# A change to a kernel

A Trainium2 kernel in raw Bass. Each change is traced through the code before it is run; then its result is given, and at the end why.

## The inputs

From the reference program:

~~~python
D_MODEL = 2048
BATCH = 1
SEQ = 256
DEPTH = 1
CTX_LEN = 256
GRID_W = 64
MIX_WIDTH = D_MODEL
MLSTM_HEAD_DIM = 128
MLSTM_HEADS = (MIX_WIDTH // 2) // MLSTM_HEAD_DIM
MLSTM_WIDTH = MLSTM_HEADS * MLSTM_HEAD_DIM
MLSTM_CHUNK = 128
DIFF_V_DIM = 128
DIFF_QK_DIM = DIFF_V_DIM // 2
DIFF_HEADS = (MIX_WIDTH - MLSTM_WIDTH) // DIFF_V_DIM
DIFF_WIDTH = DIFF_HEADS * DIFF_V_DIM
ROPE_FREQS = DIFF_QK_DIM // 4
ROPE_BASE = 10000.0
Q_BLOCK = 128
D_FF = 5632
CONV_W = 3
N_MOD = 6
EPS = 1e-6
OFF_MQ = 0
OFF_MK = MLSTM_WIDTH
OFF_MV = 2 * MLSTM_WIDTH
OFF_MO = 3 * MLSTM_WIDTH
OFF_MG = 4 * MLSTM_WIDTH
OFF_DQ = OFF_MG + 4 * MLSTM_HEADS
OFF_DK = OFF_DQ + DIFF_HEADS * 2 * DIFF_QK_DIM
OFF_DV = OFF_DK + DIFF_HEADS * 2 * DIFF_QK_DIM
IN_COLS = OFF_DV + DIFF_WIDTH
DEPTH_2 = 2
ROPE_THETA = 10000.0
GQA_HEADS = 8
GQA_KV_HEADS = 2
GQA_GROUP = GQA_HEADS // GQA_KV_HEADS
GQA_HEAD_DIM = 128
GQA_WIDTH = GQA_HEADS * GQA_HEAD_DIM
MLA_HEADS = 8
MLA_NOPE_DIM = 128
MLA_ROPE_DIM = 64
def setup_inputs(seed=0):
    out = dict(first_inputs(seed))
    for name, value in second_inputs(seed + 1).items():
        if name != "x":
            out[name + "_2"] = value
    return out
def setup_inputs(seed=0):
    import zlib
    import numpy as np
    out = dict(_drawn_inputs(seed))
    spreads = {}
    factors = {'g_pre_mix': 4.003,
     'g_post_mix': 3.4,
     'conv_qk_b': 8.0,
     'g_mlstm': 6.493,
     'lambda_q1': 8.0,
     'lambda_k1': 2.952,
     'lambda_q2': 2.944,
     'g_diff': 4.935,
     'g_pre_ffn': 2.818,
     'g_post_ffn': 3.78,
     'conv_ffn_b': 7.447,
     'ctx_2': 4.299,
     'b_ada_2': 8.0,
     'norm_g_2': 8.0,
     'q_gain_2': 8.0,
     'k_gain_2': 8.0,
     'cq_gain_2': 8.0,
     'ckv_gain_2': 8.0,
     'w_uq_2': 3.735,
     'final_g_2': 2.911}
    for name, (base, spread) in spreads.items():
        noise = np.random.default_rng([zlib.crc32(name.encode()), seed]).standard_normal(out[name].shape)
        drawn = base * np.exp(spread * noise) if base else spread * noise
        out[name] = __import__('jax').numpy.asarray(drawn.astype(out[name].dtype))
    for name, factor in factors.items():
        out[name] = (out[name] * factor).astype(out[name].dtype)
    return out
~~~

## The kernel

This version passes the check below. Parts that the changes do not touch are left out, as marked.

~~~python
import math
from contextlib import ExitStack
import numpy as np
import concourse.bass as bass
from concourse import mybir
F32 = mybir.dt.float32
F32R = mybir.dt.float32r
I32 = mybir.dt.int32
ACT = mybir.ActivationFunctionType
ALU = mybir.AluOpType
AX_X = mybir.AxisListType.X
P = 128
D = 2048
KT = D // P
LAT_TILES = (0, 1)
ALL_TILES = (0, 1, 2, 3)
CTX_TILES = (2, 3)
TOK = 4 * P
HEADS = 8
HD = 128
# ... lines 21 to 36 left out
C_IDENT, C_TRIU, C_TRIL = 0, 128, 256
# ... lines 38 to 44 left out
def host_constants():
# ... lines 46 to 49 left out
    lat, ctx = np.float32([1, 1, 0, 0, 1]), np.float32([0, 0, 1, 1, 1])
# ... lines 51 to 76 left out
    def __init__(self, kind, w, ktiles, col, width, tiles, lhs, act, dve, pe=None, pool=None, store=None):
        self.kind, self.w, self.ktiles, self.col, self.width = kind, w, ktiles, col, width
        self.tiles, self.lhs = tiles, lhs
# ... lines 80 to 135 left out
def build(nc, A):
    ctx = ExitStack()
    with ctx:
        def sem(name):
            return ctx.enter_context(nc.semaphore(name))
        BASE = 16512
        KB = 1024
# ... lines 143 to 147 left out
        def place(name, shape, at, dt=F32):
            return nc.alloc_sbuf_tensor_at(name, shape, dt, offset=at)
        bank = ctx.enter_context(nc.psum_tensor("bank", [P, 8 * 512], F32))
        banks = [bank[:, 512 * i:512 * i + 512] for i in range(8)]
# ... lines 152 to 168 left out
        ident = cst[:, C_IDENT:C_IDENT + P]
# ... lines 170 to 221 left out
        lat_lo = sem("lat_lo")
# ... lines 223 to 239 left out
        norm_split = sem("norm_split")
        t_pe = sem("t_pe")
        t_act = sem("t_act")
        t_dve = sem("t_dve")
        t_pool = sem("t_pool")
        a_prep = sem("a_prep")
# ... lines 246 to 251 stand in the diff
        a_exp = sem("a_exp")
        a_probs = sem("a_probs")
        a_tr = sem("a_tr")
        a_trcopy = sem("a_trcopy")
        a_pv = sem("a_pv")
        a_out = sem("a_out")
# ... lines 258 to 268 left out
        g_stored = [sem(f"g_stored{i}") for i in range(2)]
# ... lines 270 to 275 left out
        x_spill = nc.dram_tensor("x_spill", [2 * P, D], F32, kind="Internal").ap()
# ... lines 277 to 281 left out
        def stage(early=None, ready=None, fill=0, **engines):
            stage_count[0] += 1
            program.append(("stage", (early, ready, fill), engines))
# ... lines 285 to 375 left out
        def head_norms(dve, parts, stats, scratch, after=None):
# ... lines 377 to 503 left out
        stage(early={"act": s0_act_loads}, pool=s0_pool, pe=s0_pe, act=s0_act, dve=s0_dve)
# ... lines 505 to 521 left out
                    def act(e, g, i=i):
                        if i >= 2:
                            e.wait_ge(mod_out, i - 1)
                        e.activation(mrow[i % 2][0:4, :], banks[g.bank][0:4, :], ACT.Copy).then_inc(row_ready, 1)
# ... lines 526 to 534 left out
                    def dve(e, g, i=i, vec=vec, q=q):
                        e.wait_ge(mod_out, i + 1)
                        e.tensor_copy(modv[:, vec, 4 * q:4 * q + 4, :],
                                      banks[g.bank + 1][:, 8 * (i % 2):8 * (i % 2) + 8].rearrange("p (k c) -> p k c", c=2)
                                      ).then_inc(mod_evac_dve, 1)
# ... lines 540 to 545 left out
        def sum_groups(w, b, pair, blk, vec=None, both=0, row=None, gain=None):
            out = []
            for half in range(D // FMA_W):
# ... lines 549 to 555 left out
                turned = max(acc_used[a] for a in mine)
# ... lines 557 to 644 left out
        fill = {}
        n_seen = {"k": KT, "sq": 1, "res": 0}
# ... lines 647 to 651 left out
        def norm_join(group0, X, nt, z, tmp, hi, lo, gain, v_shift, v_scale, pre, late):
            kb = n_seen["k"]
# ... lines 654 to 659 left out
                def dve(e):
                    if q >= 2:
                        e.wait_ge(norm_tr, kb + 2 * q - 2)
                    for t in range(nt):
                        last = e.tensor_scalar(z[:, q % 2, t, :], X[:, t, 2 * P * q:2 * P * q + 2 * P], tiny[:, 56 + t:57 + t], None, ALU.mult)
                    last.then_inc(norm_rows, 1)
# ... lines 666 to 735 left out
            def pe(e, bank):
                e.wait_ge(lat_lo, n - 1)
                for t in range(len(tiles)):
                    mm = e.transpose(bank[:, P * t:P * t + P], X[:, t, P * k:P * k + P], ident)
                mm.then_inc(lat_tr, 1)
            def act(e, bank):
                e.wait_ge(lat_tr, n)
                e.activation(hi[:, k, 0:w], bank[:, 0:w], ACT.Copy, scale=vecT[:, scale + k:scale + k + 1]).then_inc(lat_hi, 1)
            def dve(e, bank):
                e.wait_ge(lat_hi, n)
                e.scalar_tensor_tensor(lo[:, k, 0:w], bank[:, 0:w], vecT[:, scale + k:scale + k + 1],
                                       hi[:, k, 0:w].bitcast(F32), ALU.mult, ALU.subtract).then_inc(lat_lo, 1)
# ... lines 748 to 750 left out
            def pe(e, bank):
                e.wait_ge(lat_lo, n - 1)
                for t in range(4):
                    mm = e.transpose(bank[:, P * t:P * t + P], X[:, t, :], ident)
                mm.then_inc(lat_tr, 1)
            def act(e, bank):
                e.wait_ge(lat_tr, n)
                e.activation(hi[:, :], bank[:, :], ACT.Copy).then_inc(lat_hi, 1)
            def dve(e, bank):
                e.wait_ge(lat_hi, n)
                e.tensor_tensor(lo[:, :], bank[:, :], hi[:, :].bitcast(F32), ALU.subtract).then_inc(lat_lo, 1)
            return pe, act, dve
        def turn_join(group0, X, tiles, hi, lo, order, held=0, more=None):
# ... lines 764 to 781 left out
                def act(e):
                    for i in (2 * q, 2 * q + 1):
                        e.wait_ge(cat_tr, base + i + 1)
                        e.activation(hi[:, 2 * order[q] + i % 2, 0:w], banks[b0 + i % 4][:, 0:w], ACT.Copy).then_inc(cat_hi_done, 1)
                return act
            def lo_dve(q):
                def dve(e):
                    for i in (2 * q, 2 * q + 1):
                        k = 2 * order[q] + i % 2
                        e.wait_ge(cat_hi_done, base + i + 1)
                        e.tensor_tensor(lo[:, k, 0:w], banks[b0 + i % 4][:, 0:w], hi[:, k, 0:w].bitcast(F32),
                                        ALU.subtract).then_inc(cat_lo_done, 1)
# ... lines 794 to 806 left out
            def turned(e):
# ... lines 808 to 810 left out
            def act(e, g):
                for j, t in enumerate(g.tiles):
                    if j % 2 == 0:
                        last = e.activation(dst(t), banks[g.bank + j][:, 0:g.width], func)
                last.then_inc(evac_act, 1)
            return act
        def dve_copies(dst):
            def dve(e, g):
                for j, t in enumerate(g.tiles):
                    if j % 2 == 1:
                        last = e.tensor_copy(dst(t), banks[g.bank + j][:, 0:g.width])
                last.then_inc(evac_dve, 1)
# ... lines 823 to 826 left out
            def act(e, g):
                for j, t in enumerate(g.tiles):
                    last = e.activation(dst(t), banks[g.bank + j][:, 0:g.width], ACT.Copy)
                last.then_inc(evac_act, 1)
            def dve(e, g):
                e.sem_inc(evac_dve, 1)
            return Group("A", w, ktiles, col, width, tiles, lhs, act, dve)
        a_items, a_heads, a_kheads = [0], [0], [0]
        def attention(nheads, qtiles, key_tiles, comps, scale, q_of, k_of, v_of, out_of, bufs, group=1, pool=None, extra={}, ahead=0, probs_free=None):
            qT, kT, Pb, PT = bufs
            nq, nk = len(qtiles), len(key_tiles)
            items = [(h, n) for h in range(nheads) for n in range(nq)]
            N = len(items)
            ib, hb, kb = a_items[0], a_heads[0], a_kheads[0]
# ... lines 841 to 844 left out
            keys = nk * P
# ... lines 846 to 849 left out
            if C == 2:
                q_bank, k_bank, scores_banks, turned, products = banks[7], banks[1], ((2, 3), (4, 5)), (0, 0), (6, 6)
            else:
                q_bank, k_bank, scores_banks, turned, products = banks[0], banks[1], ((2,), (3,)), (4, 5), (6, 7)
            lag = 3 - C
            def pe_prep(e, h):
                g = hb + h
                if new_k(h):
                    if h > 0:
                        e.wait_ge(a_kcopy, kidx(h))
                    for n, t in enumerate(key_tiles):
                        e.transpose(k_bank[:, P * n:P * n + P], k_of(h, t), ident)
                if h > 0:
                    e.wait_ge(a_qcopy, g)
                for n, t in enumerate(qtiles):
                    mm = e.transpose(q_bank[:, P * n:P * n + P], q_of(h, t), ident)
                mm.then_inc(a_prep, 1)
            def sbank(i, c):
                return banks[scores_banks[i % 2][c]]
            def pe_scores(e, i):
                h, n = items[i]
                gi = ib + i
                e.wait_ge(a_kcopy, kidx(h) + 1)
                e.wait_ge(a_qcopy, hb + h + 1)
                if i >= 2:
                    e.wait_ge(a_exp, gi - 1)
# ... lines 876 to 880 left out
                mm.then_inc(a_scores, 1)
            def pe_turn(e, i):
                gi = ib + i
                e.wait_ge(a_exp if C == 1 else a_probs, gi + 1)
# ... lines 885 to 889 left out
            def pe_pv(e, i):
# ... lines 891 to 893 left out
                if i >= lag:
                    e.wait_ge(a_out, gi - lag + 1)
# ... lines 896 to 899 left out
            def pe(e):
                for s in range(-3, N + 1):
                    if s in extra:
                        e.wait_ge(a_kcopy, kidx(items[min(s + 2, N - 1)][0]) + 1)
# ... lines 904 to 912 left out
            def act_kcopy(e, h):
                e.wait_ge(a_prep, hb + h + 1)
                if h >= 2 * group:
                    e.wait_ge(a_scores, ib + (h - group) * nq)
                e.activation(kT[:, kidx(h) % 2, 0:keys], k_bank[:, 0:keys], ACT.Copy).then_inc(a_kcopy, 1)
            def act_exp(e, i):
                gi = ib + i
                e.wait_ge(a_max, gi + 1)
                if i == 0 and probs_free is not None:
                    e.wait_ge(*probs_free)
# ... lines 923 to 927 left out
                last.then_inc(a_exp, 1)
            def stat(i, c, what, n=1):
                o = 72 + (i % 4) * 4 * C + what * C + c
                return tiny[:, o:o + n]
            def act_trcopy(e, i):
# ... lines 933 to 936 left out
                e.activation(PT[:, i % 2, 0:keys], banks[turned[i % 2]][:, 0:keys], ACT.Copy).then_inc(a_trcopy, 1)
# ... lines 938 to 950 left out
            def dve_qcopy(e, h):
                e.wait_ge(a_prep, hb + h + 1)
                if h >= 2:
                    e.wait_ge(a_scores, ib + (h - 1) * nq)
                last = e.tensor_scalar(qT[:, h % 2, 0:nq * P], q_bank[:, 0:nq * P], scale, None, ALU.mult)
                last.then_inc(a_qcopy, 1)
            def dve_max(e, i):
                e.wait_ge(a_scores, ib + i + 1)
                if i >= 4:
                    e.wait_ge(a_out, ib + i - 3)
# ... lines 961 to 963 left out
            def dve_probs(e, i):
                e.wait_ge(a_exp, ib + i + 1)
                if C == 1:
                    e.reciprocal(stat(i, 0, 2), stat(i, 0, 1)).then_inc(a_probs, 1)
# ... lines 968 to 970 left out
                e.scalar_tensor_tensor(Pb[:, i % 2, 0, 0:keys], Pb[:, i % 2, 1, 0:keys], stat(i, 0, 3),
                                       Pb[:, i % 2, 0, 0:keys], ALU.mult, ALU.add).then_inc(a_probs, 1)
            def dve_out(e, i):
                h, n = items[i]
                e.wait_ge(a_pv, ib + i + 1)
                e.wait_ge(a_probs, ib + i + 1)
                o = out_of(h, qtiles[n])
                e.tensor_scalar(o, banks[products[i % 2]][:, 0:P], stat(i, 0, 2), None, ALU.mult).then_inc(a_out, 1)
            def dve(e):
                for s in range(-3, N + 1):
                    if 0 <= s + 3 < N and items[s + 3][1] == 0:
                        dve_qcopy(e, items[s + 3][0])
                    if s in extra:
                        extra[s][2](e, k_bank)
                    if 0 <= s + 2 < N:
                        dve_max(e, s + 2)
                    if 0 <= s + 1 < N:
                        dve_probs(e, s + 1)
                    if 0 <= s - 1 < N:
                        dve_out(e, s - 1)
                    for n in range(ahead):
                        if s == N - 2 * (ahead - n) + 1:
# ... lines 993 to 1044 stand in the diff
                    e.wait_ge(a_trcopy, ib + i - 1)
                for j in range(len(span_of(i)[0])):
                    mm = e.transpose(banks[turned[i % 2]][:, P * j:P * j + P], Pb[:, i % 2, P * j:P * j + P], ident)
                mm.then_inc(a_tr, 1)
            def pe_pv(e, i):
                tiles = span_of(i)[0]
                e.wait_ge(a_trcopy, ib + i + 1)
                if i >= 2:
                    e.wait_ge(a_out, ib + i - 1)
                for j, t in enumerate(tiles):
                    mm = e.matmul(banks[products[i % 2]][:, 0:P], PT[:, i % 2, P * j:P * j + P], v_of(items[i][0], t),
# ... lines 1056 to 1064 stand in the diff
                        pe_turn(e, s)
                    if 0 <= s - 1 < N:
                        pe_pv(e, s - 1)
            def stat(i, what):
                o = 72 + 4 * (i % 4) + what
                return tiny[:, o:o + 1]
# ... lines 1071 to 1076 stand in the diff
                             bias=stat(i, 0), accum_out=stat(i, 1)).then_inc(a_exp, 1)
            def act_trcopy(e, i):
                keys = span_of(i)[2]
                e.wait_ge(a_tr, ib + i + 1)
                if i >= 2:
# ... lines 1082 to 1094 stand in the diff
                    e.wait_ge(a_out, ib + i - 3)
                e.reduce_max(stat(i, 0), banks[score_banks[i % 2]][:, 0:span_of(i)[2]], AX_X, negate=True).then_inc(a_max, 1)
            def dve_sums(e, i):
                e.wait_ge(a_exp, ib + i + 1)
# ... lines 1099 to 1121 stand in the diff
        mods = mod_groups(w_mod, b_mod, 0, [(0, 0), (1, 1)])
        w_ada, b_ada = A["w_ada_2"], A["b_ada_2"]
        sums_mix = sum_groups(w_mod, b_mod, 0, 2, row=0, gain=A["g_post_mix"][0])
        rows_mix = n_rows[0]
        sums_ffn = sum_groups(w_mod, b_mod, 0, 3, vec=3) + sum_groups(w_mod, b_mod, 0, 4, vec=4)
        sums_post = sum_groups(w_mod, b_mod, 0, 5, row=1, gain=A["g_post_ffn"][0])
        rows_ffn = n_rows[0]
# ... lines 1129 to 1134 left out
        hT_hi = place("b1_hT_hi", [P, KT, TOK], H0, F32R)
        hT_lo = place("b1_hT_lo", [P, KT, TOK], H0 + 32 * KB, F32R)
        junk1 = place("b1_junk", [P, D], W0 + 32 * KB)
        tmp1 = place("b1_tmp", [P, 4, TOK], W0 + 40 * KB)
        xT = place("b1_xT", [P, KT, TOK], H0 + 32 * KB)
# ... lines 1140 to 1149 left out
            def dve(e):
                e.tensor_scalar(x1[:, t, :], x1[:, t, :], tiny[:, 56 + t:57 + t], None, ALU.mult).then_inc(norm_x, 1)
# ... lines 1152 to 1163 left out
        def start_copy(k0):
            def act(e):
                for k in range(k0, k0 + 2):
                    e.wait_ge(norm_tr, k + 1)
                    e.activation(xT[:, k, :], banks[2 + k % XB][:, :], ACT.Copy).then_inc(norm_copy, 1)
            return act
        def start_scales(q):
            def dve(e):
                sc = modv[:, 1, QK * q:QK * q + QK, :]
                g = vecT[:, V_GMIX + QK * q:V_GMIX + QK * q + QK].unsqueeze(2).broadcast_to([P, QK, 2])
                e.wait_ge(mod_evac_dve, 2 * q + 2)
                e.scalar_tensor_tensor(sc, sc, 1.0, g, ALU.add, ALU.mult).then_inc(norm_mod, 1)
# ... lines 1176 to 1193 left out
        def start_split(k):
            def dve(e):
# ... lines 1196 to 1200 left out
                e.tensor_tensor(hT_lo[:, k, :], tmp1[:, k % 4, :], hT_hi[:, k, :].bitcast(F32),
                                ALU.subtract).then_inc(norm_split, 1)
            return dve
        def start_wait(k):
            def pe(e):
                e.wait_ge(norm_split, k + 2)
# ... lines 1207 to 1310 left out
        mq = place("b1_mq", [P, 8, 256], W0 + 16 * KB)
# ... lines 1312 to 1316 left out
        def conv_evac(g, w_at, b_at, ntile_feat, feat0, dst, ntok):
# ... lines 1318 to 1320 left out
            def act_part(e, g):
                for j in range(4):
                    f = feat0 + j
                    e.activation(dst[:, j, :], banks[g.bank + j][:, 0:ntok], ACT.Identity,
                                 bias=vecT[:, b_at + f:b_at + f + 1],
                                 scale=vecT[:, w_at + ntile_feat + f:w_at + ntile_feat + f + 1]).then_inc(conv_in, 1)
# ... lines 1327 to 1343 left out
            def act(e, g):
                ap(e, g)
                e.wait_ge(conv_in, 4 * n + 4)
                e.sem_inc(evac_act, 1)
# ... lines 1348 to 1374 left out
            def act(e, g):
                for j in (0, 2):
                    last = e.activation(mv[:, j, 4 * q:4 * q + 4, 0:HD],
                                        banks[g.bank + j][:, :].rearrange("p (h d) -> p h d", d=HD), ACT.Copy)
                last.then_inc(evac_act, 1)
            def dve(e, g):
                for j in (1, 3):
                    last = e.tensor_copy(mv[:, j, 4 * q:4 * q + 4, 0:HD],
                                         banks[g.bank + j][:, :].rearrange("p (h d) -> p h d", d=HD))
                last.then_inc(evac_dve, 1)
            return Group("A", w_in, KT, 2048 + 512 * q, 512, ALL_TILES, lhs1, act, dve)
        def act_only(dst, func):
            def act(e, g):
                for j, t in enumerate(g.tiles):
                    last = e.activation(dst(t), banks[g.bank + j][:, 0:g.width], func)
                last.then_inc(evac_act, 1)
            def dve(e, g):
                e.wait_ge(unit_used, g.units[-1] + 1)
                e.sem_inc(evac_dve, 1)
# ... lines 1394 to 1406 left out
            def act(e):
                for h in range(HEADS):
                    last = e.activation(o1[:, 0, HD * h:HD * h + HD], o1[:, t, 1024 + HD * h:1024 + HD * h + HD], ACT.Square,
                                        accum_out=tiny[:, 8 * t + h:8 * t + h + 1])
                last.then_inc(diff_sq, 1)
                e.wait_ge(diff_sq, t + 1)
# ... lines 1413 to 1418 left out
            def dve(e):
                e.wait_ge(aux_landed, n_aux_gd)
                for h in range(h0, h0 + 4):
                    x = o1[:, t, 1024 + HD * h:1024 + HD * h + HD]
                    last = e.scalar_tensor_tensor(x, x, tiny[:, 16 + 8 * t + h:17 + 8 * t + h], gdb[:, :], ALU.mult, ALU.mult)
                chain(e, "dve", last)
# ... lines 1425 to 1485 left out
            def dve(e):
                e.tensor_tensor(f[:, :, sh:P], a_[:, :, sh:P], a_[:, :, 0:P - sh], ALU.max)
                e.tensor_copy(f[:, :, 0:sh], a_[:, :, 0:sh])
                e.tensor_tensor(b[:, :, 0:P - sh], b_[:, :, 0:P - sh], b_[:, :, sh:P], ALU.max)
                chain(e, "dve", e.tensor_copy(b[:, :, P - sh:P], b_[:, :, P - sh:P]))
# ... lines 1491 to 1555 left out
            def pe(e):
                e.wait_ge(t_dve, g_dve + n)
# ... lines 1558 to 1606 left out
        def m_pe(e):
# ... lines 1608 to 1610 left out
            def a(i):
                h, d = chain_of(i)
                c0, c1, a_, b_ = CH[d]
                keys, gates = banks[7 * (i % 2)], banks[1 + i % 2]
# ... lines 1615 to 1660 left out
        def m_act(e):
            def keys(i):
# ... lines 1663 to 1666 left out
                for j, (src, factor) in enumerate(((0, faded[:, d, 0]), (1, col[:, d, 1]), (0, faded[:, d, 1]),
                                                   (1, faded[:, d, 2]), (2, col[:, d, 2]))):
                    last = e.activation(kw[:, i % 2, j, :], banks[7 * (i % 2)][:, P * src:P * src + P], ACT.Copy,
                                        scale=factor[:, h:h + 1])
# ... lines 1671 to 1681 left out
            def c(i):
# ... lines 1683 to 1686 left out
                for j in range(2):
                    last = e.activation(ti[:, i % 2, j, :], banks[6][:, 129 * j:129 * j + 129], ACT.Copy,
                                        scale=col[:, d, 5 + j, h:h + 1])
# ... lines 1690 to 1765 left out
        stage(fill=SPLIT_SLOTS, pe=m_pe, act=m_act, pool=m_pool, dve=m_dve)
# ... lines 1767 to 1810 left out
            def act(e):
                for n, (t, h) in enumerate(halves):
                    e.wait_ge(norm_res, rb + n + 1)
                    chain(e, "act", e.activation(junk[:, :], out[:, t, 1024 * h:1024 * h + 1024], ACT.Square,
                                                 accum_out=tiny[:, 8 + n:9 + n]))
                e.sem_inc(norm_sq, 1)
# ... lines 1817 to 1923 left out
        load2, need2 = residual_load(X2, x_spill, gate2, 1, rows_ffn)
# ... lines 1925 to 1956 left out
        def layer(l, RA, RB, X, pre_norm, prev, late):
            last = l == 1
            tag = f"l{l}"
            qt = LAT_TILES if last else ALL_TILES
            nq = len(qt)
# ... lines 1962 to 1991 left out
                def act(e, g):
                    for j, t in enumerate(g.tiles):
                        if j % 2 == 0:
                            last = e.activation(dst(t), banks[g.bank + j][:, 0:g.width], ACT.Copy)
                    chain(e, "act", last)
                    squares(e, g, stat, parts)
# ... lines 1998 to 2018 left out
            for i, (c, dcol) in enumerate(((1536, 0), (2048, 512), (3648, 1024), (4160, 1536))):
                n = n_gst[0]
                n_gst[0] += 1
                def g_act(e, g, i=i, n=n):
                    if n >= 2:
                        e.wait_ge(g_stored[n % 2], 16 * (n // 2))
# ... lines 2025 to 2030 left out
                def g_pool(e, g, n=n, dcol=dcol):
                    e.wait_ge(evac_act, g.number + 1)
                    e.dma_start(g_spill[0:P * nq, dcol:dcol + 512].rearrange("(t p) d -> p t d", p=P),
                                gst[n % 2][:, :, :]).then_inc(g_stored[n % 2], 16)
# ... lines 2035 to 2061 left out
                def dve(e):
                    for x, y in heads:
                        last = e.scalar_tensor_tensor(x, x, y, gain, ALU.mult, ALU.mult)
                    chain(e, "dve", last)
# ... lines 2066 to 2082 left out
            def lat_scale(i0, i1):
                def act(e):
                    e.wait_ge(lat_rs, rs_now)
                    e.wait_ge(evac_dve, kr_group.number + 1)
                    for i in range(i0, i1):
                        x_ = cq[:, i, :] if i < nq else ckv[:, i - nq, :]
                        e.activation(x_, x_, ACT.Copy, scale=y_l[:, i:i + 1]).then_inc(lat_scaled, 1)
# ... lines 2090 to 2092 left out
            def in_hooks(steps):
# ... lines 2094 to 2101 left out
                work += [heads_scale(qs[4 * i:4 * i + 4], qg[:, :]) for i in range(2 * nq)]
                for t in LAT_TILES:
# ... lines 2104 to 2113 left out
            n_gst_now = n_gst[0]
            def gates_stored(e):
                e.wait_ge(g_stored[0], 16 * (n_gst_now // 2))
            gemms(gs, sums_g0 + sums_l1[0] if not last else sums_g1, then=gates_stored,
                  hosts=None if last else [(5, 15), (24, 19), (46, 15), (65, 13)],
                  hooks=in_hooks, ready=ready_norm, prev=prev, fill=3, late=late)
            kr_hi = place(tag + "_kr_hi", [P, TOK], RB + 60 * KB, F32R)
            kr_lo = place(tag + "_kr_lo", [P, TOK], RB + 62 * KB, F32R)
# ... lines 2122 to 2141 stand in the diff
            qr_dup = [o[:, t, 1024:2048].rearrange("p (h c d) -> p h c d", c=2, d=64) for t in range(nq)]
            vm = place(tag + "_vm", [P, 4, HEADS * HD], RA + 32 * KB)
            sc1 = place(tag + "_rs1", [P, 256], RB + 56 * KB)
            sc2 = place(tag + "_rs2", [P, 256], RB + 57 * KB)
            mla_scale = 192.0 ** -0.5
            def q_nope(h0):
                def act(e, g):
                    for j in range(4):
                        last = e.activation(qn[:, h0 + j, :], banks[g.bank + j][:, 0:P * nq], ACT.Copy, scale=mla_scale)
                    last.then_inc(evac_act, 1)
                def dve(e, g):
                    e.sem_inc(evac_dve, 1)
                g = Group("B", A["w_uq_2"][l], 4, 0, 512, qt, (cqT_hi, cqT_lo), act, dve)
                g.pick = (192, 0, HD, h0, 4)
                return g
            def q_rope():
                def act(e, g):
                    for j, t in enumerate(g.tiles):
# ... lines 2160 to 2165 left out
                def dve(e, g):
                    e.sem_inc(evac_dve, 1)
# ... lines 2168 to 2172 left out
                def act(e, g):
                    for j in range(4):
                        last = e.activation(k_hi[:, h0 + j, :], banks[g.bank + j][:, :], ACT.Copy)
                        last.then_inc(k_hi_done, 1)
                    e.wait_ge(k_hi_done, kn)
                    e.sem_inc(evac_act, 1)
                def dve(e, g):
                    for j in range(4):
                        e.wait_ge(k_hi_done, kn - 3 + j)
                        last = e.tensor_tensor(k_lo[:, h0 + j, :], banks[g.bank + j][:, :], k_hi[:, h0 + j, :].bitcast(F32),
                                               ALU.subtract)
                    last.then_inc(evac_dve, 1)
# ... lines 2185 to 2197 left out
            def qr_hooks(steps):
                hooks = {"pe": {}, "act": {}, "dve": {}, "pool": {}}
                parts = []
                for t in LAT_TILES:
# ... lines 2202 to 2204 left out
                    parts.append(lambda e, t=t: chain(e, "dve", e.tensor_copy(qr_dup[t][:, :, 1, :], qr_dup[t][:, :, 0, :])))
                hook(hooks, "dve", main_units(steps, 1, uq_group), qr_ready)
                for n, part in enumerate(parts):
                    hook(hooks, "dve", main_units(steps, 1 + n, uq_group), part)
                return hooks
            if last:
                gemms(gs, hooks=qr_hooks)
# ... lines 2212 to 2220 stand in the diff
                e.wait_ge(g_stored[1], 16 * (n_gst_now // 2))
                aux_dmas(e, [(gl[:, :, :], g_spill[0:P * nq, :].rearrange("(t p) d -> p t d", p=P))])
            n_gl = n_seen["gl"] = n_seen.get("gl", 0) + nq
            def gl_gate(e):
                gl_pool(e)
                e.wait_ge(aux_landed, need2)
# ... lines 2227 to 2236 stand in the diff
            n_gate = 1 if last else 2
            load_gate = gate_load(gate, 4 if last else 2, n_gate, rows_l1 if last else rows_l0)
            Xr = place(tag + "_Xr", [P, nq, D], RA)
            yt = place(tag + "_yt", [P, 512], RA + 48 * KB)
            need3 = aux_total(2)
            def res_pool(e):
                load_gate(e)
                turned(e)
# ... lines 2245 to 2250 left out
            rj = place(tag + "_rj", [P, 512], RA + 52 * KB)
            zf = place("fin_z", [P, 2, D], RA + 16 * KB) if last else None
            n_res = n_seen.setdefault("out", 0)
            n_seen["out"] += 4 * nq
            def res_act(i):
                def act(e, g):
                    for j, t in enumerate(g.tiles):
                        e.wait_ge(res_out, n_res + nq * i + j + 1)
# ... lines 2259 to 2262 left out
            def res_dve(i):
                def dve(e, g):
# ... lines 2265 to 2268 left out
                    for j, t in enumerate(g.tiles):
                        chain(e, "dve", e.tensor_tensor(yt[:, :], banks[g.bank + j][:, :], gate[:, t // 2, c], ALU.mult))
                        e.tensor_tensor(Xr[:, t, c], Xr[:, t, c], yt[:, :], ALU.add).then_inc(res_out, 1)
                        e.wait_ge(res_out, n_res + nq * i + j + 1)
# ... lines 2273 to 2277 left out
                def dve(e):
                    c = slice(512 * i, 512 * i + 512)
                    for t in LAT_TILES:
                        x_ = e.tensor_tensor(zf[:, t, c], Xr[:, t, c], fg_[:, c], ALU.mult)
                    chain(e, "dve", x_)
# ... lines 2283 to 2287 left out
            join, ready_cat, turned = turn_join(gs[0], o, qt, c_hi, c_lo, list(range(8)), more=loads_at)
# ... lines 2289 to 2292 left out
            if not last:
# ... lines 2294 to 2296 left out
                def spill(e):
                    e.wait_ge(res_out, n_res + 4 * nq)
# ... lines 2299 to 2306 left out
            def fin_act(e):
                e.wait_ge(fin_out, 1)
                for h in range(2):
                    c = slice(1024 * h, 1024 * h + 1024)
                    e.activation(zf[:, 1, c], zf[:, 1, c], ACT.Copy, scale=tiny[:, 61:62]).then_inc(fin_act_out, 1)
# ... lines 2312 to 2356 left out
        def walk(e, who, do_gemms, split=None):
            n_bar = 0
            pending = False
            for at, (kind, how, what) in enumerate(program):
# ... lines 2361 to 2363 left out
                else:
# ... lines 2365 to 2368 left out
                    early, ready, ahead = how
# ... lines 2370 to 2382 left out
                    barrier(e, who, n_bar, wait=who != "pe" or ready is None)
        block = ctx.enter_context(nc.Block())
        @block.sync
        def _(sp):
# ... lines 2387 to 2419 left out
        def act_split(e, g, j):
# ... lines 2421 to 2426 left out
            e.activation(slot(w_hi[u % SPLIT_SLOTS], g.width), slot(raw[s % RAW_SLOTS], g.width),
                         ACT.Copy).then_inc(hi_ready, 1)
# ... lines 2429 to 2434 left out
        def _(act):
# ... lines 2436 to 2451 left out
        def _(dve):
            walk(dve, "dve", lambda e, ph: split_and_leave(e, "dve", ph, dve_split, dve_leave, ph.side), dve_split)
        @block.gpsimd
        def _(pool):
# ... lines 2456 to 2503 left out
        def _(pe):
# ... lines 2505 to 2554 left out
~~~

## The check

Each version is built for the chip and then run in the instruction-level simulator with its race detector on. The run must end, and the outputs must be finite and agree with the reference within bounds. A version can fail by a data race, a semaphore race, a deadlock, NaN or inf, wrong values, a read of memory that it has not written, or a refusal by the build. The simulator fills memory that was never written with NaN and refuses most reads of bytes that still belong to an earlier tile.

## Change 1, to the kernel above

~~~diff
--- before.py
+++ after.py
@@ -246,6 +246,7 @@
         a_kcopy = sem("a_kcopy")
         a_qcopy = sem("a_qcopy")
         a_qhi = sem("a_qhi")
+        a_khi = sem("a_khi")
         k_hi_done = sem("k_hi_done")
         a_scores = sem("a_scores")
         a_max = sem("a_max")
@@ -993,52 +994,95 @@
                             fill["dve"](e, n)
             stage(fill=ahead, pe=pe, act=act, dve=dve, pool=pool or (lambda e: None))
         a_splits = [0]
-        def latent_attention(qtiles, keys_of, qn, qr_of, k_hi, k_lo, kr_hi, kr_lo, v_of, out_of, bufs, gated, pool):
-            q_hi, q_lo, qr, Pb, PT = bufs
-            nq = len(qtiles)
-            items = [(h, n) for h in range(HEADS) for n in range(nq)]
-            N = len(items)
+        def queries_nope_rope(nq, qn, qr_of, q_hi, q_lo, qr, k_hi, k_lo, kr_hi, kr_lo):
             ib, hb, sb = a_items[0], a_heads[0], a_splits[0]
-            a_items[0] += N
-            a_heads[0] += HEADS
-            a_splits[0] += HEADS
             w = nq * P
-            q_bank, score_banks, turned, products = banks[0], (2, 3), (4, 5), (6, 7)
-            def span_of(i):
-                tiles = keys_of(qtiles[items[i][1]])
-                return tiles, slice(P * tiles[0], P * tiles[-1] + P), P * len(tiles)
-            def pe_prep(e, h):
+            q_bank = banks[0]
+            def pe(e, h):
                 if h > 0:
                     e.wait_ge(a_qcopy, hb + h)
-                for n, t in enumerate(qtiles):
-                    mm = e.transpose(q_bank[:, P * n:P * n + P],
-                                     qr_of(h, t), ident)
+                for n in range(nq):
+                    mm = e.transpose(q_bank[:, P * n:P * n + P], qr_of(h, n), ident)
                 mm.then_inc(a_prep, 1)
-            def act_prep(e, h):
+            def act(e, h):
                 if h >= 2:
                     e.wait_ge(a_scores, ib + (h - 1) * nq)
                 e.activation(q_hi[:, h % 2, 0:w], qn[:, h, 0:w], ACT.Copy)
                 e.wait_ge(a_prep, hb + h + 1)
                 e.activation(qr[:, h % 2, 0:w], q_bank[:, 0:w], ACT.Copy).then_inc(a_qhi, 1)
-            def dve_prep(e, h):
+            def dve(e, h):
                 e.wait_ge(a_qhi, sb + h + 1)
                 low = qr[64:128, h % 2, 0:w]
                 e.tensor_tensor(low, q_bank[64:128, 0:w], low.bitcast(F32), ALU.subtract)
                 e.tensor_tensor(q_lo[:, h % 2, 0:w], qn[:, h, 0:w], q_hi[:, h % 2, 0:w].bitcast(F32),
                                 ALU.subtract).then_inc(a_qcopy, 1)
-            def pe_scores(e, i):
-                h, n = items[i]
-                _, c, keys = span_of(i)
-                b = banks[score_banks[i % 2]][:, 0:keys]
-                r = slice(P * n, P * n + P)
-                e.wait_ge(a_qcopy, hb + h + 1)
-                if i >= 2:
-                    e.wait_ge(a_exp, ib + i - 1)
+            def scores(e, b, h, r, c):
                 e.matmul(b, q_hi[:, h % 2, r], k_hi[:, h, c], start=True, stop=False)
                 e.matmul(b, q_hi[:, h % 2, r], k_lo[:, h, c], start=False, stop=False)
                 e.matmul(b, q_lo[:, h % 2, r], k_hi[:, h, c], start=False, stop=False)
                 e.matmul(b, qr[:, h % 2, r], kr_hi[:, c], start=False, stop=False)
-                e.matmul(b, qr[:, h % 2, r], kr_lo[:, c], start=False, stop=True).then_inc(a_scores, 1)
+                return e.matmul(b, qr[:, h % 2, r], kr_lo[:, c], start=False, stop=True)
+            return pe, act, dve, scores
+        def queries_grouped(nq, q_of, k_of, scale, q_hi, q_lo, k_hi, k_lo, k_free):
+            ib, hb, sb = a_items[0], a_heads[0], a_splits[0]
+            khb = n_seen.setdefault("khi", 0)
+            a_kheads[0] += HEADS // 4
+            n_seen["khi"] += HEADS // 4
+            w = nq * P
+            q_bank, k_bank = banks[0], banks[1]
+            def pe(e, h):
+                if h % 4 == 0:
+                    if h > 0:
+                        e.wait_ge(lat_lo, k_free)
+                    for t in ALL_TILES:
+                        e.transpose(k_bank[:, P * t:P * t + P], k_of(h // 4, t), ident)
+                if h > 0:
+                    e.wait_ge(a_qcopy, hb + h)
+                for n in range(nq):
+                    mm = e.transpose(q_bank[:, P * n:P * n + P], q_of(h, n), ident)
+                mm.then_inc(a_prep, 1)
+            def act(e, h):
+                e.wait_ge(a_prep, hb + h + 1)
+                if h % 4 == 0:
+                    e.activation(k_hi[:, h // 4, :], k_bank[:, :], ACT.Copy).then_inc(a_khi, 1)
+                if h >= 2:
+                    e.wait_ge(a_scores, ib + (h - 1) * nq)
+                e.activation(q_hi[:, h % 2, 0:w], q_bank[:, 0:w], ACT.Copy, scale=scale).then_inc(a_qhi, 1)
+            def dve(e, h):
+                if h % 4 == 0:
+                    e.wait_ge(a_khi, khb + h // 4 + 1)
+                    e.tensor_tensor(k_lo[:, h // 4, :], k_bank[:, :], k_hi[:, h // 4, :].bitcast(F32), ALU.subtract).then_inc(a_kcopy, 1)
+                e.wait_ge(a_qhi, sb + h + 1)
+                e.scalar_tensor_tensor(q_lo[:, h % 2, 0:w], q_bank[:, 0:w], scale, q_hi[:, h % 2, 0:w].bitcast(F32),
+                                       ALU.mult, ALU.subtract).then_inc(a_qcopy, 1)
+            def scores(e, b, h, r, c):
+                e.matmul(b, q_hi[:, h % 2, r], k_hi[:, h // 4, c], start=True, stop=False)
+                e.matmul(b, q_hi[:, h % 2, r], k_lo[:, h // 4, c], start=False, stop=False)
+                return e.matmul(b, q_lo[:, h % 2, r], k_hi[:, h // 4, c], start=False, stop=True)
+            return pe, act, dve, scores
+        def layer_attention(qtiles, keys_of, queries, v_of, out_of, bufs, gated=None, pool=None, extra={}, ahead=0, probs_free=None):
+            prep_pe, prep_act, prep_dve, scores = queries
+            Pb, PT = bufs
+            nq = len(qtiles)
+            items = [(h, n) for h in range(HEADS) for n in range(nq)]
+            N = len(items)
+            ib, hb, kb = a_items[0], a_heads[0], a_kheads[0]
+            a_items[0] += N
+            a_heads[0] += HEADS
+            a_splits[0] += HEADS
+            score_banks, turned, products = (2, 3), (4, 5), (6, 7)
+            def span_of(i):
+                tiles = keys_of(qtiles[items[i][1]])
+                return tiles, slice(P * tiles[0], P * tiles[-1] + P), P * len(tiles)
+            def new_head(s):
+                return 0 <= s + 4 < N and items[s + 4][1] == 0
+            def pe_scores(e, i):
+                h, n = items[i]
+                _, c, keys = span_of(i)
+                e.wait_ge(a_qcopy, hb + h + 1)
+                if i >= 2:
+                    e.wait_ge(a_exp, ib + i - 1)
+                scores(e, banks[score_banks[i % 2]][:, 0:keys], h, slice(P * n, P * n + P), c).then_inc(a_scores, 1)
             def pe_turn(e, i):
                 e.wait_ge(a_exp, ib + i + 1)
                 if i >= 2:
@@ -1056,9 +1100,12 @@
                                   start=j == 0, stop=j == len(tiles) - 1)
                 mm.then_inc(a_pv, 1)
             def pe(e):
-                for s in range(-3, N + 1):
-                    if 0 <= s + 3 < N and items[s + 3][1] == 0:
-                        pe_prep(e, items[s + 3][0])
+                for s in range(-4, N + 1):
+                    if s in extra:
+                        e.wait_ge(a_kcopy, kb if s > 4 * nq - 4 else kb - 1)
+                        extra[s][0](e, banks[1])
+                    if new_head(s):
+                        prep_pe(e, items[s + 4][0])
                     if 0 <= s + 2 < N:
                         pe_scores(e, s + 2)
                     if 0 <= s < N:
@@ -1071,6 +1118,8 @@
             def act_exp(e, i):
                 keys = span_of(i)[2]
                 e.wait_ge(a_max, ib + i + 1)
+                if i == 0 and probs_free is not None:
+                    e.wait_ge(*probs_free)
                 if i >= 2:
                     e.wait_ge(a_tr, ib + i - 1)
                 e.activation(Pb[:, i % 2, 0:keys], banks[score_banks[i % 2]][:, 0:keys], ACT.Exp,
@@ -1082,13 +1131,18 @@
                     e.wait_ge(a_pv, ib + i - 1)
                 e.activation(PT[:, i % 2, 0:keys], banks[turned[i % 2]][:, 0:keys], ACT.Copy).then_inc(a_trcopy, 1)
             def act(e):
-                for s in range(-3, N + 1):
-                    if 0 <= s + 3 < N and items[s + 3][1] == 0:
-                        act_prep(e, items[s + 3][0])
+                for s in range(-4, N + 1):
                     if 0 <= s + 1 < N:
                         act_exp(e, s + 1)
+                    if s in extra:
+                        extra[s][1](e, banks[1])
                     if 0 <= s < N:
                         act_trcopy(e, s)
+                    if new_head(s):
+                        prep_act(e, items[s + 4][0])
+                    for n in range(ahead):
+                        if s == N - 2 * (ahead - n):
+                            fill["act"](e, n)
             def dve_max(e, i):
                 e.wait_ge(a_scores, ib + i + 1)
                 if i >= 4:
@@ -1099,23 +1153,32 @@
                 e.reciprocal(stat(i, 2), stat(i, 1)).then_inc(a_probs, 1)
             def dve_out(e, i):
                 h, n = items[i]
-                if i == 0:
+                o = out_of(h, qtiles[n])
+                product = banks[products[i % 2]][:, 0:P]
+                if i == 0 and gated is not None:
                     e.wait_ge(aux_landed, gated[1])
                 e.wait_ge(a_pv, ib + i + 1)
                 e.wait_ge(a_probs, ib + i + 1)
-                e.scalar_tensor_tensor(out_of(h, qtiles[n]), banks[products[i % 2]][:, 0:P], stat(i, 2), gated[0](h, qtiles[n]),
-                                       ALU.mult, ALU.mult).then_inc(a_out, 1)
+                if gated is not None:
+                    e.scalar_tensor_tensor(o, product, stat(i, 2), gated[0](h, qtiles[n]), ALU.mult, ALU.mult).then_inc(a_out, 1)
+                else:
+                    e.tensor_scalar(o, product, stat(i, 2), None, ALU.mult).then_inc(a_out, 1)
             def dve(e):
-                for s in range(-3, N + 1):
-                    if 0 <= s + 3 < N and items[s + 3][1] == 0:
-                        dve_prep(e, items[s + 3][0])
+                for s in range(-4, N + 1):
+                    if s in extra:
+                        extra[s][2](e, banks[1])
                     if 0 <= s + 2 < N:
                         dve_max(e, s + 2)
                     if 0 <= s + 1 < N:
                         dve_sums(e, s + 1)
                     if 0 <= s - 1 < N:
                         dve_out(e, s - 1)
-            stage(pe=pe, act=act, dve=dve, pool=pool)
+                    if new_head(s):
+                        prep_dve(e, items[s + 4][0])
+                    for n in range(ahead):
+                        if s == N - 2 * (ahead - n) + 1:
+                            fill["dve"](e, n)
+            stage(fill=ahead, pe=pe, act=act, dve=dve, pool=pool or (lambda e: None))
         w_mod, b_mod = A["w_mod"][0], A["b_mod"]
         x1 = place("b1_x", [P, 4, D], W0)
         x_dram, ctx_dram = A["x"][0], A["ctx"][0]
@@ -2122,20 +2185,19 @@
             pieces = [turn_piece(cq, qt, k_, cqT_hi, cqT_lo, V_CQ[l]) for k_ in range(4)]
             pieces += [turn_piece(ckv, ALL_TILES, k_, ckT_hi, ckT_lo, V_CKV[l]) for k_ in range(4)]
             pieces.append(rows_piece(ckv_kr[:, :, 512:640], kr_hi, kr_lo))
-            FIRST = 6
+            FIRST = 6 if last else 0
+            keys_of = lambda t: ALL_TILES if t in LAT_TILES else CTX_TILES
             T = RB + 42 * KB
-            bufs = (place(tag + "_gqT", [P, 2, TOK], T), place(tag + "_gkT", [P, 2, TOK], T + 4 * KB),
-                    place(tag + "_gP", [P, 2, 1, TOK], T + 8 * KB), place(tag + "_gPT", [P, 2, TOK], T + 12 * KB))
-            def gqa(qtiles, ktiles, extra={}, ahead=0, probs_free=None):
-                attention(HEADS, qtiles, ktiles, 1, HD ** -0.5,
-                          lambda h, t: q[:, t, HD * h:HD * h + HD],
-                          lambda h, t: k[:, t, HD * (h // 4):HD * (h // 4) + HD],
-                          lambda h, t: v[:, t, HD * (h // 4):HD * (h // 4) + HD],
-                          lambda h, t: o[:, t, HD * h:HD * h + HD], bufs, group=4, extra=extra, ahead=ahead, probs_free=probs_free)
-            gqa(LAT_TILES, ALL_TILES, {FIRST + n: p for n, p in enumerate(pieces)}, 3 if last else 0,
-                (g_stored[1], 16 * (n_gst_now // 2)))
-            if not last:
-                gqa(CTX_TILES, CTX_TILES, {}, 3)
+            gbufs = (place(tag + "_gq_hi", [P, 2, TOK], T, F32R), place(tag + "_gq_lo", [P, 2, TOK], RA + 4 * KB, F32R),
+                     place(tag + "_gk_hi", [P, 2, TOK], T + 4 * KB, F32R), place(tag + "_gk_lo", [P, 2, TOK], RA + 12 * KB, F32R))
+            queries = queries_grouped(nq, lambda h, n: q[:, n, HD * h:HD * h + HD],
+                                      lambda hk, t: k[:, t, HD * hk:HD * hk + HD], HD ** -0.5, *gbufs, n_seen["lat"] - (len(pieces) if last else 0))
+            layer_attention(qt, keys_of, queries,
+                            lambda h, t: v[:, t, HD * (h // 4):HD * (h // 4) + HD],
+                            lambda h, t: o[:, t, HD * h:HD * h + HD],
+                            (place(tag + "_gP", [P, 2, TOK], T + 8 * KB), place(tag + "_gPT", [P, 2, TOK], T + 12 * KB)),
+                            extra={FIRST + n: p for n, p in enumerate(pieces)}, ahead=3,
+                            probs_free=(g_stored[1], 16 * (n_gst_now // 2)))
             k_hi = place(tag + "_k_hi", [P, HEADS, TOK], RB, F32R)
             k_lo = place(tag + "_k_lo", [P, HEADS, TOK], RB + 16 * KB, F32R)
             qn = place(tag + "_qn", [P, HEADS, P * nq], RB + 32 * KB)
@@ -2212,9 +2274,9 @@
             else:
                 gemms(gs, sums_l1[1][0:1], hosts=[(2, 12)], hooks=qr_hooks)
             T = RA + 48 * KB
-            bufs2 = (place(tag + "_mq_hi", [P, 2, TOK], T, F32R), place(tag + "_mq_lo", [P, 2, TOK], T + 4 * KB, F32R),
-                     place(tag + "_mqr", [P, 2, TOK], RB + 56 * KB, F32R),
-                     place(tag + "_mP", [P, 2, TOK], T + 8 * KB), place(tag + "_mPT", [P, 2, TOK], T + 12 * KB))
+            mq = (place(tag + "_mq_hi", [P, 2, TOK], T, F32R), place(tag + "_mq_lo", [P, 2, TOK], T + 4 * KB, F32R),
+                  place(tag + "_mqr", [P, 2, TOK], RB + 56 * KB, F32R))
+            mbufs = (place(tag + "_mP", [P, 2, TOK], T + 8 * KB), place(tag + "_mPT", [P, 2, TOK], T + 12 * KB))
             gl = place(tag + "_gl", [P, nq, D], R0 + 4 * KB * RAW_SLOTS)
             need2 = aux_total(1)
             def gl_pool(e):
@@ -2227,10 +2289,11 @@
                 for t in range(nq):
                     e.tensor_tensor(o[:, t, 0:1024], o[:, t, 0:1024], gl[:, t, 0:1024], ALU.mult).then_inc(gl_done, 1)
                 e.wait_ge(gl_done, n_gl)
-            latent_attention(qt, lambda t: ALL_TILES if t in LAT_TILES else CTX_TILES, qn, lambda h, t: o[:, t, 1024 + HD * h:1024 + HD * h + HD], k_hi, k_lo, kr_hi, kr_lo,
-                             lambda h, t: vm[:, t, HD * h:HD * h + HD],
-                             lambda h, t: o[:, t, 1024 + HD * h:1024 + HD * h + HD], bufs2,
-                             (lambda h, t: gl[:, t, 1024 + HD * h:1024 + HD * h + HD], need2), gl_gate)
+            queries = queries_nope_rope(nq, qn, lambda h, n: o[:, n, 1024 + HD * h:1024 + HD * h + HD], *mq, k_hi, k_lo, kr_hi, kr_lo)
+            layer_attention(qt, keys_of, queries,
+                            lambda h, t: vm[:, t, HD * h:HD * h + HD],
+                            lambda h, t: o[:, t, 1024 + HD * h:1024 + HD * h + HD], mbufs,
+                            gated=(lambda h, t: gl[:, t, 1024 + HD * h:1024 + HD * h + HD], need2), pool=gl_gate)
             c_hi = place(tag + "_cat_hi", [P, KT, P * nq], RB, F32R)
             c_lo = place(tag + "_cat_lo", [P, KT, P * nq], RB + 8 * KB * nq, F32R)
             gate = place(tag + "_gate", [P, 1 if last else 2, D], RA + 32 * KB)
~~~

### Trace

1. Hunks in order.
- A semaphore `a_khi` is added.
- `latent_attention` becomes `queries_nope_rope`, `queries_grouped` and `layer_attention`. These use q in bank 0, k in bank 1, scores in banks 2/3, turns in 4/5 and products in 6/7.
- The `pe`, `act` and `dve` loops start at -4 and take `extra`, the `act` and `dve` loops also take `ahead`, and the act/dve head preparation moves to the end of a step.
- `act_exp` gains `probs_free`, and `dve_out` gains an ungated form.
- The call site drops two `gqa` calls for one. It places gq_hi at T, gk_hi at T+4 KB, gq_lo at RA+4 KB and gk_lo at RA+12 KB. `FIRST` becomes 0 in layer 0.
- The latent call is rewritten with `mq` and `mbufs`.

2. Argument binding. `*gbufs` gives q_hi, q_lo, k_hi, k_lo, and then k_free, matching the signature. `*mq` gives q_hi, q_lo, qr, followed by the four k tensors, also matching. `mq` is local to `layer` and shadows the b1 buffer harmlessly in the printed lines. `qr_of(h, n)` now takes an index. For qt (0,1) or (0,1,2,3) the index equals the tile.

3. Counter bases. `queries_*` reads ib, hb and sb before `layer_attention` adds N and 8, so both see the same bases. `a_kheads[0] += 2` happens in `queries_grouped`, before kb is read, so kb = base+2 and kb-1 = base+1. The increments of a_kcopy are one per `h % 4 == 0`, two per layer. For a_khi, khb is 0 and then 2, with waits khb+1 and khb+2. `a_qhi` rises once per head in both forms, and `a_splits` rises by 8 per call. All agree.

4. Layer 0 by hand: nq=4, N=32, s=-4..32. At s=-4, PE transposes k head 0 into bank 1 and q head 0 into bank 0, then a_prep reaches hb+1. ACT copies k_hi (a_khi 1) and q_hi (a_qhi 1). DVE writes k_lo (a_kcopy 1), waits for a_qhi, and writes q_lo (a_qcopy 1). PE scores item 0 at s=-2 after a_qcopy hb+1. Head 1 comes at s=0, where PE waits a_qcopy hb+1, met since s=-4.

5. Can the pieces collide in bank 1? In layer 0 they run at s=0..8. PE first waits `a_kcopy, kb if s > 4 * nq - 4 else kb - 1`; here 8 is not above 12, so it needs k head 0 copied. Key head 1 comes with item 16, at s=12, after `e.wait_ge(lat_lo, k_free)`. There k_free is the count after all nine pieces, and the last DVE subtraction is at s=8. ACT's reads precede that through lat_hi. The bank is free and the wait can be met.

6. Last layer: nq=2, N=16, pieces at s=6..14, key head 1 at item 8, s=4. k_free is the count minus nine, already met, so nothing there protects bank 1 from k head 0's readers. Is that a race? By s=3, PE has scored item 5, head 2, after `a_qcopy` hb+3. DVE issued k_lo of head 0 before the first q_lo, and the Trainium skill's PSUM page says the VectorE queue is strict FIFO. The kernel's own `low` write in `queries_nope_rope` is likewise published only by the next instruction's a_qcopy. ACT's read came before, through a_khi. So the old bank contents are finished with. Pieces from s=6 on need kb, given by DVE at the end of s=4.

7. Does the moved preparation deadlock? Take layer 1, s=4, h=4. ACT runs exp(5), whose maximum DVE produced at s=3; then trcopy(4), needing PE's turn(4), which follows scores(6); then prep waiting `a_scores, ib + 6`, met by item 5. DVE at s=4 does max(6), sums(5), out(3), then prep. out(3) needs pv(3), issued by PE at s=4 after trcopy(3). PE scores(6) needs a_qcopy hb+4 for head 3, prepared at s=2. Head 4 is first scored at s=6. No cycle. With an extra at s, ACT does exp(s+1) first, whose maximum is DVE's at s-1, then the piece; DVE starts s with the piece. PE issues it first. It progresses. At s=16 only pv(15) and out(15) remain.

8. q double buffers: for head 2 ACT waits a_scores of head 0's last item before overwriting slot 0. DVE's q_lo write follows a_qhi of that head. In layer 0, h=2 at s=4 waits ib+4, with scores through item 6 issued. Bank 0 is rewritten only after a_qcopy hb+h. ACT and DVE reads are separated by a_qhi.

9. Masks and shapes. In layer 0, context items have tiles (2,3), c = 256:512, keys = 256. Scores use k columns 256:512, Pb 0:256, and two turns and products with v tiles 2 and 3. That equals the removed CTX/CTX call. Latent items use all 512. Scores fit one bank. Scale is applied in both q_hi and q_lo, so q_hi + q_lo = q·scale. The three products omit only lo·lo. Operands are F32R from ACT or DVE into SBUF, as in the latent path.

10. Space. gq_hi, gk_hi, gP and gPT are 4 KB each, filling T..T+16 KB = RB+58 KB, below kr_hi at RB+60 KB. That is the range of the former four buffers. What holds RA+4..8 and RA+12..16 KB? The placement of `o` is left out. The printed places (vm at RA+32 KB, m buffers at RA+48..64 KB, cat and k in RB, Xr at RA after `turned`) fit `o` at RA with 8 KB rows. Then the two ranges are exactly columns 1024:2048 of tiles 0 and 1. The grouped outputs write only columns 0:1024, and the second half is filled by a later phase. This is an inference, not a printed line.

11. DMA still reading gst: `then=gates_stored` waits g_stored[0], and `probs_free` waits g_stored[1] before exp(0) writes gP. gPT follows exp. gq_hi and gk_hi sit where qT and kT were written equally early. The order is kept.

12. Does FIRST=0 read unfinished cq or ckv? Scaling happens in the gemm hooks of the previous phase, with a barrier between. The first piece's `lat_lo, n - 1` is already met. cqT and ckT destinations are left out; starting earlier in the same stage adds no new neighbour except gq_lo and gk_lo, covered by the layout of step 10.

13. Fill and statistics. The fill hooks run at s=26, 28 and 30 for ACT in layer 0 and one later for DVE, each inside the range. `stat` keeps offset 72+4·(i%4), and dve_max waits for a_out of i-4. A product bank is rewritten after a_out of i-2. The ungated `tensor_scalar` has one PSUM input and a [P,1] pointer, as in `attention`.

14. Weighing. No fault follows from the printed lines. The riskiest new access is gq_lo and gk_lo inside RA, resting on unprinted placement. Next is the bank 1 rewrite at s=4 in the last layer, closed by `e.wait_ge(a_qcopy, hb + h + 1)` in `pe_scores` with DVE's FIFO. The forecast is a pass.

Verdict before the run: it passes the check (chance of passing: 85 in 100).

### Result

The version passed the check. It also gave the right result on a Trainium2 chip.

## Why change 1 passed

A near version deadlocked:

~~~text
DeadlockException: Deadlock detected!
simulate(): machine quiescent with 29 timeline(s) still parked — deadlock:
  core 0 I-11619: parked on SemWait { wait: SyncWait { sync_type: semaphore, id: 179, ant_name: Some("a_khi"), wait_mode: sem_ge_imm, wait_value: Some(9), wait_reg: None }, receive_overhead_ns: 7 }
  core 0 I-14142: parked on SemWait { wait: SyncWait { sync_type: semaphore, id: 125, ant_name: Some("stage_done"), wait_mode: sem_ge_imm, wait_value: Some(28), wait_reg: None }, receive_overhead_ns: 8 }
[cut]
~~~

From that version to this one:

~~~diff
--- before.py
+++ after.py
@@ -1025,6 +1025,8 @@
             return pe, act, dve, scores
         def queries_grouped(nq, q_of, k_of, scale, q_hi, q_lo, k_hi, k_lo, k_free):
-            ib, hb, sb, kb = a_items[0], a_heads[0], a_splits[0], a_kheads[0]
+            ib, hb, sb = a_items[0], a_heads[0], a_splits[0]
+            khb = n_seen.setdefault("khi", 0)
             a_kheads[0] += HEADS // 4
+            n_seen["khi"] += HEADS // 4
             w = nq * P
             q_bank, k_bank = banks[0], banks[1]
@@ -1049,5 +1051,5 @@
             def dve(e, h):
                 if h % 4 == 0:
-                    e.wait_ge(a_khi, kb + h // 4 + 1)
+                    e.wait_ge(a_khi, khb + h // 4 + 1)
                     e.tensor_tensor(k_lo[:, h // 4, :], k_bank[:, :], k_hi[:, h // 4, :].bitcast(F32), ALU.subtract).then_inc(a_kcopy, 1)
                 e.wait_ge(a_qhi, sb + h + 1)
@@ -1101,5 +1103,5 @@
                 for s in range(-4, N + 1):
                     if s in extra:
-                        e.wait_ge(a_kcopy, kb - 1 if items[max(s, 0)][0] < 4 else kb)
+                        e.wait_ge(a_kcopy, kb if s > 4 * nq - 4 else kb - 1)
                         extra[s][0](e, banks[1])
                     if new_head(s):
@@ -2190,5 +2192,5 @@
                      place(tag + "_gk_hi", [P, 2, TOK], T + 4 * KB, F32R), place(tag + "_gk_lo", [P, 2, TOK], RA + 12 * KB, F32R))
             queries = queries_grouped(nq, lambda h, n: q[:, n, HD * h:HD * h + HD],
-                                      lambda hk, t: k[:, t, HD * hk:HD * hk + HD], HD ** -0.5, *gbufs, n_seen["lat"])
+                                      lambda hk, t: k[:, t, HD * hk:HD * hk + HD], HD ** -0.5, *gbufs, n_seen["lat"] - (len(pieces) if last else 0))
             layer_attention(qt, keys_of, queries,
                             lambda h, t: v[:, t, HD * (h // 4):HD * (h // 4) + HD],
~~~

Each wait must aim at a count that its own semaphore can reach. `attention` advances `a_kheads` and raises `a_kcopy`, but never raises `a_khi`. `queries_grouped` therefore counts `a_khi` separately: `khb = n_seen.setdefault("khi", 0)` gives waits for 1 and 2, then 3 and 4.

The near version used `kb + h // 4 + 1`. Its message shows `a_khi` parked at 9. With `h = 0` that means `kb = 8`, likely the key heads counted by the earlier `attention` call. Only two `a_khi` increments exist per layer, so 9 is unreachable. The `stage_done` wait for 28 is likely the stage behind it.

Two more lines differ, and no run isolates them. With plain `n_seen["lat"]` as `k_free`, the last layer's PE would wait at s=4 for pieces that start at s=6. That is a likely deadlock, assuming the left-out piece builders advance the count. The old `a_kcopy` test would accept `kb - 1` at s=6 and 7, though key head 1 is transposed at s=4, which leaves its readers of bank 1 uncovered at s=6; by s=7 PE has passed the `a_qcopy` wait for head 4 in `pe_scores`. `kb if s > 4 * nq - 4` covers both trips. The rule comes from the code, and the first deadlock from the message.

The trace in hindsight. The forecast was right. Step 3 decided it, with `khb` at 0 and then 2. It matched each `a_khi` wait to its increments, though it did not mention that `attention` makes the two bases differ. Steps 5 and 6 covered both other repaired lines: nine pieces at s=0..8 in layer 0, and s=6..14 in the last layer with key head 1 at s=4. Step 10 placed `o` by inference and step 12 rested on left-out destinations. The pass settles both doubts for the simulator, and the correct chip run supports them there. Steps 5 and 6 also took the advance of `n_seen["lat"]` from left-out builders.

To carry over. When one kernel-wide count serves as the base for waits on a newly added semaphore, check that every earlier phase advancing the count also raises that semaphore. Where extra pieces share a bank, check that a wait for their count stands after they are issued.
